# A change to a kernel

A Trainium2 kernel in Tile. Each change is traced through the code before it is run; then its result is given, and at the end why.

## The inputs

From the reference program:

~~~python
D_MODEL = 2048
BATCH = 1
SEQ = 256
DEPTH = 1
GRID_W = 64
CTX_LEN = 256
N_MIXERS = 2
S5_GROUP = 16
S5_GROUPS = D_MODEL // S5_GROUP
S5_STATE = 64
S5_DT_MIN = 0.001
S5_DT_MAX = 0.1
HG_HEADS = 16
HG_DK = D_MODEL // HG_HEADS
HG_DV = D_MODEL // HG_HEADS
HG_CHUNK = 32
MLP_HIDDEN = 4 * D_MODEL
NORM_EPS = 1e-6
kernel_name = "hybrid_s5_hgrn2_prefix_dit"
_drawn_inputs = setup_inputs
def setup_inputs(seed: int = 0) -> dict:
    key = jax.random.key(seed)
    ks = iter(jax.random.split(key, 32))
    d = D_MODEL
    n_s5 = (DEPTH + N_MIXERS - 1) // N_MIXERS
    n_hg = DEPTH // N_MIXERS
    f32 = jnp.float32
    def nrm(shape, scale):
        return scale * jax.random.normal(next(ks), shape, f32)
    def gain(shape):
        return 1.0 + 0.05 * jax.random.normal(next(ks), shape, f32)
    return {
        "x": nrm((BATCH, SEQ, d), 1.0),
        "c": nrm((BATCH, d), 1.0),
        "ctx": nrm((BATCH, CTX_LEN, d), 1.0),
        "c_ctx": nrm((d,), 1.0),
        "w_mod": nrm((DEPTH, d, 6 * d), 0.5 * d ** -0.5),
        "b_mod": nrm((DEPTH, 6 * d), 0.02),
        "norm_mix_pre": gain((DEPTH, d)),
        "norm_mix_post": gain((DEPTH, d)),
        "norm_mlp_pre": gain((DEPTH, d)),
        "norm_mlp_post": gain((DEPTH, d)),
        "w_mlp_in": nrm((DEPTH, d, MLP_HIDDEN), d ** -0.5),
        "w_mlp_out": nrm((DEPTH, MLP_HIDDEN, d), MLP_HIDDEN ** -0.5),
        "s5_a_re": -0.5 + nrm((n_s5, 2, S5_GROUPS, S5_STATE), 0.01),
        "s5_a_im": math.pi * jnp.arange(S5_STATE, dtype=f32) + nrm((n_s5, 2, S5_GROUPS, S5_STATE), 0.01),
        "s5_log_dt": jax.random.uniform(next(ks), (n_s5, 2, S5_GROUPS), f32,
                                        math.log(S5_DT_MIN), math.log(S5_DT_MAX)),
        "s5_b_re": nrm((n_s5, 2, S5_GROUPS, S5_STATE, S5_GROUP), (2 * S5_GROUP) ** -0.5),
        "s5_b_im": nrm((n_s5, 2, S5_GROUPS, S5_STATE, S5_GROUP), (2 * S5_GROUP) ** -0.5),
        "s5_c_re": nrm((n_s5, 2, S5_GROUPS, S5_GROUP, S5_STATE), S5_STATE ** -0.5),
        "s5_c_im": nrm((n_s5, 2, S5_GROUPS, S5_GROUP, S5_STATE), S5_STATE ** -0.5),
        "s5_d": nrm((n_s5, d), 1.0),
        "s5_w_glu": nrm((n_s5, d, 2 * d), d ** -0.5),
        "hg_w_in": nrm((n_hg, d, 5 * d), d ** -0.5),
        "hg_lb_raw": nrm((2, n_hg, HG_HEADS * HG_DK), 0.1),
        "hg_o_norm": gain((n_hg, d)),
        "hg_w_out": nrm((n_hg, d, d), d ** -0.5),
    }
def setup_inputs(seed=0):
    import zlib
    import numpy as np
    out = dict(_drawn_inputs(seed))
    spreads = {}
    factors = {'ctx': 95.424,
     'c_ctx': 166.944,
     'norm_mix_pre': 3.328,
     'norm_mix_post': 3.592,
     'norm_mlp_pre': 3.552,
     'norm_mlp_post': 3.723,
     's5_a_re': 200.0,
     's5_a_im': 4.012,
     's5_log_dt': 4.585,
     's5_b_re': 4.807,
     's5_b_im': 4.799,
     's5_c_re': 4.79,
     's5_c_im': 4.796}
    for name, (base, spread) in spreads.items():
        noise = np.random.default_rng([zlib.crc32(name.encode()), seed]).standard_normal(out[name].shape)
        drawn = base * np.exp(spread * noise) if base else spread * noise
        out[name] = __import__('jax').numpy.asarray(drawn.astype(out[name].dtype))
    for name, factor in factors.items():
        out[name] = (out[name] * factor).astype(out[name].dtype)
    return out
~~~

## The kernel

This version passes the check below. Parts that the changes do not touch are left out, as marked.

~~~python
import math
from contextlib import ExitStack
import concourse.bass as bass
import concourse.tile as tile
from concourse import mybir
from concourse._compat import with_exitstack
F32 = mybir.dt.float32
F32R = mybir.dt.float32r
AF = mybir.ActivationFunctionType
ALU = mybir.AluOpType
PSUM = bass.MemoryType.PSUM
D = 2048
T = 256
G = 128
H = 16
P = 64
L = 8
C = T // L
HID = 4 * D
KT = D // 128
NQ = 4
GQ = G // NQ
BQ = GQ // 8
EPS = 1e-6
RAWBUFS = 3
UNITS = (6, 6, 4)
PI = math.pi
MAGIC = 12582912.0
SIN_LIM = 3.1415925
TWO_PI = (6.28125, 1.9350051879882812e-3, 3.019915981956753e-7)
class Done(Exception):
    pass
class Plan:
    def __init__(self, start):
        self.free = dict(start)
        self.tasks = []
        self.rings = {}
    def ring(self, name, slots):
        self.rings[name] = ([], sorted(slots), [])
    def add(self, eng, dur, fn, after=(), prio=0, take=(), give=(), lag=0.25):
        t = dict(eng=eng, dur=dur, fn=fn, prio=prio, take=take, give=give, lag=lag, n=len(self.tasks), ready=0.0, kids=[], wait=0)
        for a in after:
            p, l = a if isinstance(a, tuple) else (a, None)
            if l is None:
                l = (0.0 if eng == "PE" else 0.13) if p["eng"] == eng and eng != "SP" else p["lag"]
            p["kids"].append((t, l))
            t["wait"] += 1
        for r in take:
            self.rings[r][2].append(t)
        self.tasks.append(t)
        return t
    def run(self, verbose=None, dry=False):
        cand = {e: [] for e in self.free}
        for t in self.tasks:
# ... lines 55 to 91 left out
def body(tc, nc, I, O, dbg=None):
    ctx = ExitStack()
    with ctx:
        _body(ctx, tc, nc, I, O, dbg or {})
def _body(ctx, tc, nc, I, O, dbg):
    V, S, A, PE, GP = nc.vector, nc.sync, nc.scalar, nc.tensor, nc.gpsimd
    ctx.enter_context(tc.manual_schedule())
    def tt(eng, out, a, b, op):
        eng.tensor_tensor(out=out, in0=a, in1=b, op=op)
    mark = dbg.get("mark", lambda l: None)
    def act(out, in_, f=AF.Copy, **kw):
        A.activation(out=out, in_=in_, func=f, **kw)
    const = ctx.enter_context(tc.tile_pool(name="const", bufs=1))
    rawp = ctx.enter_context(tc.tile_pool(name="raw", bufs=1))
    RB = RAWBUFS
    ident = const.tile([128, 128], F32, name="ident")
    selh = const.tile([128, 128], F32, name="selh")
    m8 = const.tile([128, 8], F32, name="m8")
    sel4 = const.tile([128, 4], F32, name="sel4")
    cst = const.tile([128, 2 * KT + 30], F32, name="cst")
    epst = const.tile([128, 1], F32, name="epst")
    bcol = const.tile([128, 3, 16], F32, name="bcol")
    evg = const.tile([128, 512], F32, name="evg")
    shc = const.tile([128, 4, 4], F32, name="shc")
# ... lines 116 to 120 left out
    def kitem(kind, kt):
        return (("k", kind, kt), I["wk"][kt * 128:(kt + 1) * 128, (kind - 2) * D:(kind - 1) * D], [128, D])
# ... lines 123 to 141 left out
    if limit:
        items = [it for it in items if it[0][0] in limit]
    order = {it[0]: n for n, it in enumerate(items)}
    def load_to(n):
        while nload[0] < min(n, len(items)):
            key, src, shape = items[nload[0]]
            t = rawp.tile([128, 2048], F32, tag="raw", bufs=RB, name="raw")
# ... lines 149 to 157 left out
    def take(key):
        load_to(order[key] + 1)
        return loaded.pop(key)
    def done(key):
        load_to(order[key] + 1 + RB)
    pzt = ExitStack()
    zt = pzt.enter_context(tc.tile_pool(name="zt", bufs=1, side="right"))
    xz = [zt.tile([128, 2048], F32, name=f"xz{q}") for q in range(NQ)]
    NB = G // 8
    unit_of, first_of = [], []
    for n, nb in enumerate(UNITS):
        first_of.append(len(unit_of))
        unit_of += [n] * nb
    GUM = max(UNITS) * 8
    p1 = ExitStack()
    with p1:
        sb = p1.enter_context(tc.tile_pool(name="s5", bufs=1))
        pp = p1.enter_context(tc.tile_pool(name="ps5", bufs=1, space=PSUM))
        def pst(tag, bufs, name=None):
            return pp.tile([128, 512], F32, tag=tag, bufs=bufs, name=name or tag)
        Qr = sb.tile([128, NB, L, 8], F32, name="Qr")
        Qi = sb.tile([128, NB, L, 8], F32, name="Qi")
        Pr = sb.tile([128, NB, L, 8], F32, name="Pr")
        Pn = sb.tile([128, NB, L, 8], F32, name="Pn")
        ARS = sb.tile([128, 5, 2, 2, G], F32, name="ARS")
        rb = sb.tile([128, 3, G], F32, name="rb")
        rs = sb.tile([128, 64], F32, name="rs")
        dd = sb.tile([64, 32, H], F32, name="dd")
        vecs = {}
        nbg = [0]
        bct = {}
        def load_bc(n, b):
            bct[n, b] = sb.tile([128, 2, 8, H], F32, tag="bc" + n, bufs=2, name="bc" + n)
            S.dma_start(bct[n, b].rearrange("p r g h -> p r (g h)"), I["bc"][b, 0 if n == "b" else 1])
        pre = ExitStack()
        sq = pre.enter_context(tc.tile_pool(name="pre", bufs=1))
        are = sq.tile([128, G], F32, name="are")
        aim = sq.tile([128, G], F32, name="aim")
        ldt = sq.tile([128, G], F32, name="ldt")
        cc = sq.tile([128, KT, 2], F32, name="cc")
        m16 = sq.tile([64, H], F32, name="m16")
        dcol = sq.tile([64, 32], F32, name="dcol")
        selr = sq.tile([128, 128], F32, name="selr")
        sels = sq.tile([128, 32], F32, name="sels")
# ... lines 202 to 204 left out
        S.dma_start(cc, I["cond"])
        S.dma_start(sels, I["sels"])
        for q in range(NQ):
            S.dma_start(xz[q].rearrange("p (g i c) -> p g i c", g=GQ, i=2), I["xs"][:, q * GQ:(q + 1) * GQ])
        for n in "bsc":
            load_bc(n, 0)
        S.dma_start(ident, I["ident"])
        S.dma_start(selr, I["selr"])
        load_to(RB)
        for dst, src in ((m8, "m8"), (selh, "selh"), (rb, "rb"), (m16, "m16"), (dcol, "dcol"), (bcol, "bcol"), (sel4, "sel4")):
            S.dma_start(dst, I[src])
        V.memset(cst, 0.0)
        V.memset(epst, EPS)
        def tmp(name, shape=None):
            return sq.tile(shape or [128, G], F32, name=name)
# ... lines 220 to 223 left out
        V.tensor_tensor(out=xr, in0=are, in1=dt, op=ALU.mult)
        V.tensor_tensor(out=xi, in0=aim, in1=dt, op=ALU.mult)
        th, ex = tmp("th"), tmp("ex")
        act(th, xr, AF.Tanh, scale=0.5)
        act(ex, xr, AF.Exp)
        nr = tmp("nr")
        V.tensor_scalar(out=nr, in0=xi, scalar1=1.0 / (2 * PI), scalar2=MAGIC, op0=ALU.mult, op1=ALU.add)
        V.tensor_scalar(out=nr, in0=nr, scalar1=-MAGIC, scalar2=None, op0=ALU.add)
        for k in TWO_PI:
            V.scalar_tensor_tensor(out=xi, in0=nr, scalar=-k, in1=xi, op0=ALU.mult, op1=ALU.add)
        V.tensor_scalar(out=xi, in0=xi, scalar1=SIN_LIM, scalar2=-SIN_LIM, op0=ALU.min, op1=ALU.max)
        sn, sh = tmp("sn"), tmp("sh")
        act(sn, xi, AF.Sin)
        act(sh, xi, AF.Sin, scale=0.5)
        act(cst[:, 0:2 * KT], cc.rearrange("p k i -> p (k i)"), AF.Silu)
        mark('rms')
        ssum = pst("tr", 2, "ssum")
        for q in range(NQ):
            for b in range(BQ):
                s2 = sq.tile([128, 512], F32, tag="s2", bufs=6, name="s2")
# ... lines 244 to 247 left out
        V.scalar_tensor_tensor(out=e1, in0=ex, scalar=1.0, in1=th, op0=ALU.add, op1=ALU.mult)
        V.tensor_scalar(out=ep_, in0=e1, scalar1=1.0, scalar2=None, op0=ALU.add)
        V.tensor_tensor(out=sh, in0=sh, in1=sh, op=ALU.mult)
        V.tensor_tensor(out=sh, in0=sh, in1=ep_, op=ALU.mult)
        V.scalar_tensor_tensor(out=nre, in0=sh, scalar=-2.0, in1=e1, op0=ALU.mult, op1=ALU.add)
        li = tmp("li")
        V.tensor_tensor(out=li, in0=ep_, in1=sn, op=ALU.mult)
# ... lines 255 to 257 left out
        def g8(a):
            return a.rearrange("p (b g) -> p b g", g=8)
        V.tensor_scalar(out=pr[:, :, 0], in0=g8(nre), scalar1=1.0, scalar2=None, op0=ALU.add)
        V.tensor_copy(pi[:, :, 0], g8(li))
        def cmul(eng, o, a, b, conj=False):
            n = o[0].shape
            t = cm[eng][:, :, 0] if len(n) == 3 else cm[eng][:, :, :n[2]]
            tt(eng, o[0], a[0], b[0], ALU.mult)
            tt(eng, t, a[1], b[1], ALU.mult)
            tt(eng, o[0], o[0], t, ALU.add if conj else ALU.subtract)
            tt(eng, o[1], a[1], b[0], ALU.mult)
            tt(eng, t, a[0], b[1], ALU.mult)
            tt(eng, o[1], o[1], t, ALU.subtract if conj else ALU.add)
        def at(z, j):
            return z[0][:, :, j], z[1][:, :, j]
        def span(z, i, j):
            return z[0][:, :, i:j], z[1][:, :, i:j]
        def rept(z, j, n):
            return tuple(w[:, :, j:j + 1].to_broadcast([128, NB, n, 8]) for w in z)
        p_, q_ = (pr, pi), (qr, qi)
        cmul(V, at(p_, 1), at(p_, 0), at(p_, 0))
        cmul(V, at(p_, 3), at(p_, 1), at(p_, 1))
        cmul(GP, at(p_, 2), at(p_, 0), at(p_, 1))
        cmul(GP, span(p_, 4, 8), span(p_, 0, 4), rept(p_, 3, 4))
        den, t0, t1 = tmp("den"), tmp("t0"), tmp("t1")
        V.tensor_tensor(out=den, in0=are, in1=are, op=ALU.mult)
        V.tensor_tensor(out=t0, in0=aim, in1=aim, op=ALU.mult)
        V.tensor_tensor(out=den, in0=den, in1=t0, op=ALU.add)
        V.reciprocal(out=den, in_=den)
        V.tensor_tensor(out=t0, in0=nre, in1=are, op=ALU.mult)
        V.tensor_tensor(out=t1, in0=li, in1=aim, op=ALU.mult)
        V.tensor_tensor(out=t0, in0=t0, in1=t1, op=ALU.add)
        V.tensor_tensor(out=qr[:, :, 0], in0=g8(t0), in1=g8(den), op=ALU.mult)
        V.tensor_tensor(out=t0, in0=li, in1=are, op=ALU.mult)
        V.tensor_tensor(out=t1, in0=nre, in1=aim, op=ALU.mult)
        V.tensor_tensor(out=t0, in0=t1, in1=t0, op=ALU.subtract)
        V.tensor_tensor(out=qi[:, :, 0], in0=g8(t0), in1=g8(den), op=ALU.mult)
        cmul(V, at(q_, 1), at(q_, 0), at(p_, 0), True)
        cmul(V, span(q_, 2, 4), span(q_, 0, 2), rept(p_, 1, 2), True)
        cmul(V, span(q_, 4, 8), span(q_, 0, 4), rept(p_, 3, 4), True)
        for dst, src in ((Qr, qr), (Qi, qi)):
            act(dst[0:64], src[0:64, :, ::-1])
            act(dst[64:128], src[64:128])
        sr = sq.tile([128, 64], F32, name="sr")
        V.tensor_reduce(out=sr, in_=ssum.rearrange("p (a b) -> p b a", a=8), axis=mybir.AxisListType.X, op=ALU.add)
        sr2 = pst("tr", 2, "sr2")
        PE.matmul(sr2[:, :64], selr, sr, start=True, stop=True)
        act(rs, sr2[:, :64], AF.Sqrt, scale=1.0 / D, bias=epst)
        sqr = [tmp(f"sq{n}") for n in range(3)]
        for m in range(5):
            ar, ai = ARS[:, m, 0], ARS[:, m, 1]
# ... lines 309 to 318 left out
            V.tensor_scalar(out=ai[:, 0], in0=ai[:, 1], scalar1=-1.0, scalar2=None, op0=ALU.mult)
        V.reciprocal(out=rs, in_=rs)
        for dst, src, sg_ in ((Pr, pr, 1.0), (Pn, pi, -1.0)):
            act(dst[0:64], src[0:64], scale=sg_)
            act(dst[64:128], src[64:128, :, ::-1], scale=sg_)
        tt(GP, dd, dcol.unsqueeze(2).to_broadcast([64, 32, H]), m16.unsqueeze(1).to_broadcast([64, 32, H]), ALU.mult)
        pre.close()
        lp_ = p1.enter_context(tc.tile_pool(name="lp", bufs=1))
        wk = p1.enter_context(tc.tile_pool(name="wk", bufs=1))
        drp = p1.enter_context(tc.tile_pool(name="drp", bufs=1, space=bass.MemoryType.DRAM))
        sk = wk.tile([128, L, 4, H], F32, name="sk")
        cbd = [wk.tile([128, 8, 2, 32], F32, name=f"cbd{n}") for n in range(2)]
        for t in cbd:
            GP.memset(t, 0.0)
        plan = Plan(dbg.get("start", {"DVE": 29.0, "ACT": 33.0, "Pool": 30.0, "PE": 29.0, "SP": 26.0}))
        add = plan.add
        for name, cap in (("ada", 1), ("ev", 1), ("bcb", 2), ("bcs", 2), ("bcc", 2), ("s1e", 2), ("s2e", 1), ("sd", 1), ("cbd", 2),
                          ("k1", 1), ("e", 2), ("et", 2), ("tr", 2), ("st", 2), ("v", 2), ("yv", 1), ("sk", 1), ("W", 1), ("it", 1),
                          ("ctx", 1), ("lat", 2), ("dx", 4), ("sp", 2), ("z", 1), ("t", 1)):
            plan.ring(name, [0.0] * cap)
        plan.ring("raw", [])
        plan.rings["bcb"][1].pop(), plan.rings["bcs"][1].pop(), plan.rings["bcc"][1].pop()
        def dve(n):
            return (n * 1.04 + 66) / 1e3
        PR = dict(ada=1, T=2, st=3, V=1, W=2, om=0, E=10, D=5, D0=30, gate=0, sums="Pool", spsum="Pool")
        PR.update(dbg.get("pr", {}))
        SE = V if PR["sums"] == "DVE" else GP
        SPE = V if PR["spsum"] == "DVE" else GP
# ... lines 347 to 353 left out
        def a_mm(q, i):
            mark(f"ada a{q} {i}")
            w = take(("a", q, i))
            if i == 0:
                adab["a"] = pst("ada", 1)
            for e in range(2):
                kt = 2 * i + e
                for j in range(4):
                    PE.matmul(adab["a"][32 * j:32 * j + 32, :256], cst[:, 2 * kt:2 * kt + 32],
                              w[:, e, j // 2, (j % 2) * 256:(j % 2) * 256 + 256], start=(kt == 0), stop=(kt == KT - 1))
        def k_mm(kind, kt):
            mark(f"ada k{kind} {kt}")
            w = take(("k", kind, kt))
            if kt == 0:
                adab["k"] = pst("ada", 1)
            for j in range(4):
                PE.matmul(adab["k"][32 * j:32 * j + 32, :], cst[:, 2 * kt:2 * kt + 32], w[:, j * 512:(j + 1) * 512],
                          start=(kt == 0), stop=(kt == KT - 1))
        def vec_ev(q):
            mark(f"vec {q}")
            adab["ev"] = sb.tile([128, 256], F32, tag="ev", bufs=1, name="ev")
            act(adab["ev"], adab["a"][:, :256])
        def vec_tr(q):
            mark(f"vec {q}")
            adab["vp"] = pst("ada", 1, "vp")
            for k in range(2):
                PE.transpose(adab["vp"][:, k * 128:k * 128 + 128], adab["ev"][:, k * 128:k * 128 + 128], ident)
        def vec_mask(q):
            mark(f"vec {q}")
            adab["r2"] = r2 = sb.tile([128, 2, 2, 2, 2, 8], F32, tag="r2", bufs=1, name="r2")
            tv = adab["vp"][:, :256].rearrange("p (c k j i) -> p k i j c", c=2, k=2, j=2)
            for k in range(2):
                for i2 in range(2):
                    V.tensor_tensor(out=r2[:, k, i2], in0=tv[:, k, i2].unsqueeze(3).to_broadcast([128, 2, 2, 8]),
                                    in1=m8.unsqueeze(1).unsqueeze(1).to_broadcast([128, 2, 2, 8]), op=ALU.mult)
        def vec_sel(q):
            mark(f"vec {q}")
            PE.matmul(adab["vp"][:, 256:384], selh, adab["r2"].rearrange("p k i j c g -> p (k i j c g)"), start=True, stop=True)
        def vec_fin(q):
            mark(f"vec {q}")
            vec = sb.tile([128, 2, GQ, 2], F32, tag="vec", bufs=2, name="vec")
            ov = adab["vp"][:, 256:384].rearrange("p (k i g) -> p k g i", k=2, i=2)
            bq = rb[:, :, q * GQ:(q + 1) * GQ].unsqueeze(3)
            for k in range(2):
                V.tensor_tensor(out=vec[:, k], in0=ov[:, k], in1=bq[:, k].to_broadcast([128, GQ, 2]), op=ALU.add)
            V.scalar_tensor_tensor(out=vec[:, 1], in0=vec[:, 1], scalar=1.0,
                                   in1=bq[:, 2].to_broadcast([128, GQ, 2]), op0=ALU.add, op1=ALU.mult)
            vecs[q] = vec
        def row_ev():
            mark("row")
            act(evg, adab["k"])
        def col_mm():
            mark("col")
            adab["cp"] = pst("ada", 1, "cp")
            for m in range(4):
                PE.matmul(adab["cp"][:, m * 4:m * 4 + 4], evg[:, m * 128:(m + 1) * 128], sel4, start=True, stop=True)
        def col_fin():
            mark("col")
            V.tensor_tensor(out=shc.rearrange("p m j -> p (m j)"), in0=adab["cp"][:, :16], in1=bcol[:, 0], op=ALU.add)
# ... lines 413 to 434 left out
        ut = {}
        def xn_blk(b):
            mark(f"xn {b}")
            x = xz[b // BQ].rearrange("p (g c) -> p g c", g=GQ)[:, (b % BQ) * 8:(b % BQ) * 8 + 8]
            tt(GP, x, x, rs.unsqueeze(1).to_broadcast([128, 8, 64]), ALU.mult)
        def u_blk(b, eng):
            mark(f"u {b}")
            q, g0 = b // BQ, (b % BQ) * 8
            x = xz[q].rearrange("p (a c) -> p a c", c=C)[:, 2 * g0:2 * g0 + 16]
            for k, op in ((1, ALU.mult), (0, ALU.add)):
                v = vecs[q][:, k].rearrange("p g i -> p (g i)")[:, 2 * g0:2 * g0 + 16].unsqueeze(2).to_broadcast([128, 16, C])
                tt(eng, x, x, v, op)
        for b in range(NB):
            t = add("Pool", 1.13, lambda b=b: xn_blk(b), prio=3 + b)
            on_v = b < 2
            ut[b] = add("DVE" if on_v else "Pool", 1.2 if on_v else 2.3, lambda b=b, e=V if on_v else GP: u_blk(b, e), [t, vect[b // BQ]],
                        prio=0 if on_v else 2 + b)
        est, ett, bcl = {}, {}, {}
# ... lines 453 to 455 left out
        def e_sums(b):
            mark(f"E {b}")
            Bv = bct.pop(("b", b))
            s1 = ew.tile([128, L, 8], F32, tag="s1e", bufs=2, name="s1e")
            tt(SE, s1, Qr[:, b], Qi[:, b], ALU.add)
            s2 = ew.tile([128, 2, 8, H], F32, tag="s2e", bufs=1, name="s2e")
            tt(SE, s2[:, 0], Bv[:, 0], Bv[:, 1], ALU.add)
            tt(SE, s2[:, 1], Bv[:, 0], Bv[:, 1], ALU.subtract)
            est[b] = Bv, s1, s2
        def c_diag(b):
            mark(f"cbd {b}")
            Cv = bct.pop(("s", b))
            act(cbd[b % 2][0:64, :, :, 0:H], Cv[0:64].rearrange("p r g h -> p g r h"))
            act(cbd[b % 2][64:128, :, :, H:], Cv[64:128].rearrange("p r g h -> p g r h"))
        def e_op(b, hf, k):
# ... lines 471 to 474 left out
            if k == 0:
                est[b, hf] = (ew.tile([128, 4, L, H], F32, tag="k1e", bufs=1, name="k1"),
                              ew.tile([128, 2, 4, L, H], F32, tag="e", bufs=2, name="e"))
# ... lines 478 to 483 left out
        def e_tr(b, hf, r):
            mark(f"T {b}{hf}")
            e = est[b, hf][1]
            est["ps"] = pst("tr", 2)
            for gi in range(4):
                PE.transpose(est["ps"][:, gi * 128:(gi + 1) * 128], e[:, r, gi].rearrange("p s h -> p (s h)"), ident)
            est["ps", b, hf, r] = est["ps"]
        def e_ev(b, hf, r):
            mark(f"T {b}{hf}")
            if r == 0:
                ett[b, hf] = ew.tile([128, 4, 2, 128], F32, tag="et", bufs=2, name="et")
            act(ett[b, hf][:, :, r, :], est.pop(("ps", b, hf, r)).rearrange("p (g c) -> p g c", g=4))
        def strip(b, hf):
            mark(f"strip {b}{hf}")
            e = est[b, hf][1]
            est["st", b, hf] = st = pst("st", 2)
            for j in range(4):
                for r in range(2):
                    PE.matmul(st[32 * j:32 * j + 32, :128], cbd[b % 2][:, hf * 4 + j, r], e[:, r, j].rearrange("p s h -> p (s h)"),
                              start=(r == 0), stop=(r == 1))
        def strip_ev(b, hf):
            mark(f"strip {b}{hf}")
            lp = 2 * (b % 2) + hf
            act(sk[:, :, lp], est.pop(("st", b, hf))[:, :128].rearrange("p (s h) -> p s h", h=H))
        wst, wdt = {}, {}
        def w_tr(b2, hs):
            mark(f"W {b2}")
            wst["ps", b2, hs] = ps = pst("st", 2, "wps")
            for si in range(4):
                s = hs * 4 + si
                PE.transpose(ps[:64, si * 128:si * 128 + 128], sk[:, s].rearrange("p l h -> p (l h)"), ident)
        def w_view(b2, hs):
            return wst["ps", b2, hs][:64].rearrange("p (s j f h) -> p f j s h", s=4, j=4, f=2)
        def w_ev(b2, hs):
            mark(f"W {b2}")
            v = w_view(b2, hs)
            if hs == 0:
                wst[b2] = W = wk.tile([64, 4, 15, H], F32, tag="W", bufs=1, name="W")
                act(W[:, :, 14:10:-1], v[:, 0])
                act(W[:, :, 7:3:-1], v[:, 1])
            else:
                W = wst[b2]
                act(W[:, :, 10:7:-1], v[:, 0, :, 0:3])
                act(W[:, :, 3::-1], v[:, 1])
        def w_diag(b2):
            mark(f"W {b2}")
            W = wst[b2]
            V.tensor_tensor(out=W[:, :, 7], in0=w_view(b2, 1)[:, 0, :, 3], in1=W[:, :, 7], op=ALU.add)
            V.tensor_tensor(out=W[:, :, 7], in0=dd[:, b2 * 4:b2 * 4 + 4], in1=W[:, :, 7], op=ALU.add)
        def w_out(b2):
            mark(f"W {b2}")
            wdt[b2] = wd = drp.tile([H, 16, 240], F32, tag="wd", bufs=8, name="wd")
            for lp in range(4):
                S.dma_start(wd[:, lp * 4:lp * 4 + 4], wst[b2][16 * lp:16 * lp + 16].rearrange("p j t h -> p j (t h)"))
        itab = {}
        def load_it(b2):
            mark(f"it {b2}")
            itab[b2] = it = lp_.tile([128, 16, 128], F32, tag="it", bufs=1, name="it")
            for s in range(L):
                S.dma_start(it[16 * s:16 * s + 16], wdt[b2][:, :, (7 - s) * H:(7 - s) * H + 128])
        vst = {}
        def views(un):
            return tuple(w[:, :C * 16 * UNITS[un]].rearrange("p (k r g) -> p k r g", k=C, r=2) for w in vst[un])
        def v_mm(b, hf):
            mark(f"V {b}{hf}")
            q = b // BQ
            u = xz[q].rearrange("p (g i c) -> p g i c", g=GQ, i=2)
            et = ett.pop((b, hf))
            vst["ps", b, hf] = ps = pst("v", 2)
            pv = ps.rearrange("p (g r k) -> p g r k", g=4, r=2)
            for gi in range(4):
                ug = u[:, (b % BQ) * 8 + hf * 4 + gi]
                for d, uu in ((0, ug[:, ::-1, :]), (1, ug[:, ::-1, ::-1])):
                    for r in range(2):
                        PE.matmul(pv[64 * d:64 * d + 64, gi, r, :], et[:, gi, r, 64 * d:64 * d + 64], uu, start=True, stop=True)
        def v_ev(b, hf):
            mark(f"V {b}{hf}")
            un = unit_of[b]
            if b == first_of[un] and hf == 0:
                vst[un] = (lp_.tile([128, C * 2 * GUM], F32, tag="ctx", bufs=1, name="ctx"),
                           lp_.tile([128, C * 2 * GUM], F32, tag="lat", bufs=2, name="lat"))
            cx, lt = views(un)
            pv = vst.pop(("ps", b, hf)).rearrange("p (g r k) -> p k r g", g=4, r=2)
            gu = (b - first_of[un]) * 8 + hf * 4
            act(cx[:, :, :, gu:gu + 4], pv[:, 0:32])
            act(lt[:, 1:, :, gu:gu + 4], pv[:, 32:63])
        def step_op(un, k, n, m, prev, cur, out):
# ... lines 571 to 573 left out
            if k == 0:
                vst["t"] = wk.tile([128, 4 * 4 * GUM], F32, tag="t", bufs=1, name="t")
            tv = vst["t"][:, :n * 4 * gu].rearrange("p (n k r g) -> p n k r g", n=n, k=2, r=2)
            if k == 0 and n == 1:
                V.tensor_tensor(out=tv[:, 0], in0=ARS[:, m, :, :, gs], in1=prev[:, 0].unsqueeze(1).to_broadcast([128, 2, 2, gu]), op=ALU.mult)
            elif k == 0:
                w = [128, n, 2, 2, gu]
                V.tensor_tensor(out=tv, in0=ARS[:, m, :, :, gs].unsqueeze(1).to_broadcast(w), in1=prev.unsqueeze(2).to_broadcast(w), op=ALU.mult)
            elif k == 1:
                V.tensor_tensor(out=cur, in0=cur, in1=tv[:, :, 0], op=ALU.add)
            else:
                V.tensor_tensor(out=out, in0=cur, in1=tv[:, :, 1, ::-1], op=ALU.add)
        def steps(un, n, m, sel, t, last=False):
            gu = UNITS[un] * 8
            for k in range(3):
                give = (("t",) if k == 2 else ()) + (("ctx",) if last and k == 2 else ())
                t = [add("DVE", dve(n * gu * (4 if k == 0 else 2)), lambda k=k: step_op(un, k, n, m, *sel()), t, prio=0, give=give, take=('t',) if k == 0 else (), lag=0.13)]
            return t
        dst_, dtab, spt, yb = {}, {}, {}, {}
        def d_sums(b):
            mark(f"D {b}")
            Cv = bct.pop(("c", b))
            s1 = wk.tile([128, L, 8], F32, tag="s1d", bufs=1, name="s1d")
            tt(SE, s1, Pr[:, b], Pn[:, b], ALU.subtract)
            s2 = wk.tile([128, 2, 8, H], F32, tag="s2d", bufs=1, name="s2d")
            tt(SE, s2[:, 0], Cv[:, 0], Cv[:, 1], ALU.add)
            tt(SE, s2[:, 1], Cv[:, 1], Cv[:, 0], ALU.subtract)
            dst_[b] = Cv, s1, s2
        def d_op(b, hf, f):
            mark(f"D {b}{hf}")
            Cv, s1, s2 = dst_[b]
            hs = slice(hf * 4, hf * 4 + 4)
            n = [128, L, 4, H]
            if f == 0:
                dtab[b, hf] = wk.tile([128, 3, L, 4, H], F32, tag="dx", bufs=4, name="dx")
            p, c = ((s1, Cv[:, 0]), (Pn[:, b], s2[:, 0]), (Pr[:, b], s2[:, 1]))[f]
            tt(V, dtab[b, hf][:, f], p[:, :, hs].unsqueeze(3).to_broadcast(n), c[:, hs].unsqueeze(1).to_broadcast(n), ALU.mult)
        def sp_copy(b):
            mark(f"sp {b}")
            un = unit_of[b]
            lt = views(un)[1]
            gu = (b - first_of[un]) * 8
            spt[b] = sp = lp_.tile([128, 3, 8, C], F32, tag="sp", bufs=2, name="sp")
            act(sp[0:64, 0:2], lt[0:64, :, :, gu:gu + 8].rearrange("p c r g -> p r g c"))
            act(sp[64:128, 0:2], lt[64:128, ::-1, :, gu:gu + 8].rearrange("p c r g -> p r g c"))
        def sp_sum(b):
            mark(f"sp {b}")
            tt(SPE, spt[b][:, 2], spt[b][:, 0], spt[b][:, 1], ALU.add)
        def out_mm(b):
            mark(f"out {b}")
            b2, w = divmod(b, 2)
            sp, it = spt.pop(b), itab[b2]
            if w == 0:
                yb[b2] = pst("yv", 1, "y")
            u = xz[b // BQ].rearrange("p (g i c) -> p g i c", g=GQ, i=2)
            yv = yb[b2][:, 256 * w:256 * w + 256].rearrange("p (t e h) -> p t e h", e=2, h=H)
            for gi in range(8):
                j, e = divmod(gi, 2)
                o = yv[32 * j:32 * j + 32, :, e, :]
                dx = dtab[b, gi // 4]
                PE.matmul(o, u[:, (b % BQ) * 8 + gi, 0, :], it[:, w * 8 + gi, :].rearrange("p (t h) -> p t h", h=H), start=True, stop=False)
                for f, k in ((0, 2), (1, 0), (2, 1)):
                    PE.matmul(o, sp[:, k, gi, :], dx[:, f, :, gi % 4, :], start=False, stop=(f == 2))
        def gelu(b2):
            mark(f"z {b2}")
            yb["z", b2] = wk.tile([128, 512], F32, tag="z", bufs=1, name="z")
            act(yb["z", b2], yb[b2], AF.Gelu_apprx_tanh)
        def z_tr(b2):
            mark(f"z {b2}")
            u = xz[b2 // 2].rearrange("p (g i c) -> p g i c", g=GQ, i=2)
            V.transpose(out=u[:, (b2 % 2) * 16:(b2 % 2) * 16 + 16, 1, :], in_=yb["z", b2].rearrange("p (t c) -> p t c", c=32))
        epl = ExitStack()
        ew = epl.enter_context(tc.tile_pool(name="ew", bufs=1))
        itt, evt = {}, {}
        for b in range(NB):
# ... lines 649 to 653 left out
            for hf in range(2):
# ... lines 655 to 661 left out
                for r in range(2):
                    tps.append(add("PE", 0.45, lambda b=b, h=hf, r=r: e_tr(b, h, r), [o[3 + r]] + tps, prio=PR["T"], take=("tr",)))
                    evs.append(add("ACT", 0.52, lambda b=b, h=hf, r=r: e_ev(b, h, r), [tps[r]] + [(x, 0.0) for x in evs], prio=0,
                                   take=("et",) if r == 0 else (), give=("tr",)))
                sm = add("PE", 0.55, lambda b=b, h=hf: strip(b, h), [o[4], cb] + tps, prio=PR["st"], take=("st",), give=("e",) + (("cbd",) if hf else ()))
                lp = 2 * (b % 2) + hf
# ... lines 668 to 691 left out
                        def sel(un=un, m=m, a=lo + i * st, e=lo + i * st + (n - 1) * st + 1, st=st):
                            cx, lt = views(un)
                            cur = cx[:, a + (1 << m):e + (1 << m):st]
                            return cx[:, a:e:st], cur, lt[:, 0:1] if m == 4 else cur
                        t = steps(un, n, m, sel, t, m == 4)
                for k in range(1, C):
                    def sel(un=un, k=k):
                        lt = views(un)[1]
                        return lt[:, k - 1:k], lt[:, k:k + 1], lt[:, k:k + 1]
# ... lines 701 to 727 left out
    keep = ctx.enter_context(tc.tile_pool(name="keep", bufs=1, reuse_waits="tile"))
    whl = ctx.enter_context(tc.tile_pool(name="whl", bufs=1, reuse_waits="tile"))
    xn = [keep.tile([128, D], F32, name=f"xn{t}") for t in range(2)]
    G2 = keep.tile([128, D], F32, name="G2")
    sc2 = keep.tile([128, 4, 4], F32, name="sc2")
    ones = keep.tile([128, 128], F32, name="ones")
    st = keep.tile([128, 2, 16], F32, name="st")
    rsd = keep.tile([128, 2, 4], F32, name="rsd")
    V.memset(ones, 1.0)
    def split(key, lo_eng=V):
        mark(f"split {key[0]}")
        w = take(key)
        hi = whl.tile([128, 2048], F32R, tag="hi", bufs=2, name="hi")
        lo = whl.tile([128, 2048], F32R, tag="lo", bufs=2, name="lo")
        w = w if len(w.shape) == 2 else (w.rearrange("p a b -> p (a b)") if len(w.shape) == 3 else w.rearrange("p a b c -> p (a b c)"))
        act(hi, w)
        tt(lo_eng, lo, w, hi.bitcast(F32), ALU.subtract)
        done(key)
        return hi, lo
    def ahead(keys, split=split):
        nxt = split(keys[0])
        for n in range(len(keys)):
            cur, nxt = nxt, split(keys[n + 1]) if n + 1 < len(keys) else None
            yield keys[n], cur
    def acc_item(key, acc):
        mark("acc")
        kt = key[2]
        w = take(key)
        if kt == 0:
            V.tensor_scalar(out=acc, in0=w, scalar1=cst[:, 0:1], scalar2=None, op0=ALU.mult)
        else:
            V.scalar_tensor_tensor(out=acc, in0=w, scalar=cst[:, 2 * kt:2 * kt + 1], in1=acc, op0=ALU.mult, op1=ALU.add)
        done(key)
    def rstd(t, dst, n):
        V.tensor_reduce(out=dst, in_=st[:, t, 0:n], axis=mybir.AxisListType.X, op=ALU.add)
        act(dst, dst, AF.Sqrt, scale=1.0 / D, bias=epst)
        V.reciprocal(out=dst, in_=dst)
    p2 = ExitStack()
    with p2:
        gl = p2.enter_context(tc.tile_pool(name="glu", bufs=1, reuse_waits="tile"))
        pg = p2.enter_context(tc.tile_pool(name="psg", bufs=1, space=PSUM, reuse_waits="tile"))
        zh = gl.tile([128, KT, T], F32R, name="zh")
        zl = gl.tile([128, KT, T], F32R, name="zl")
        yg = [gl.tile([128, D], F32, name=f"yg{t}") for t in range(2)]
        G1 = gl.tile([128, D], F32, name="G1")
        acc = gl.tile([128, D], F32, name="acc")
        mark("zsplit")
        for q in range(NQ):
            z = xz[q].rearrange("p (g i c) -> p g i c", g=GQ, i=2)[:, :, 1, :]
            h_ = zh[:, q * BQ:(q + 1) * BQ].rearrange("p b (t c) -> p (b t) c", c=32)
            l_ = zl[:, q * BQ:(q + 1) * BQ].rearrange("p b (t c) -> p (b t) c", c=32)
            act(h_, z)
            V.tensor_tensor(out=l_, in0=z, in1=h_.bitcast(F32), op=ALU.subtract)
        for t in range(2):
            S.dma_start(xn[t], I["xn"][t])
        def gate(dst, kind, rows):
            for j in range(4):
                sl = slice(j * 512, (j + 1) * 512)
                bg_ = gl.tile([128, 2, 512], F32, tag="bg", bufs=1, name="bg")
                S.dma_start(bg_, I["gate"][kind][:, sl].unsqueeze(0).to_broadcast([128, 2, 512]))
                ps = pg.tile([128, 512], F32, tag=f"gl{j}", bufs=2, name="gps")
                rows(ps, j, sl)
                V.tensor_tensor(out=dst[:, sl], in0=ps, in1=bg_[:, 0], op=ALU.add)
                V.tensor_tensor(out=dst[:, sl], in0=dst[:, sl], in1=bg_[:, 1], op=ALU.mult)
        gs = ahead([("g", ps, i) for ps in range(4) for i in range(KT // 2)])
        for ps in range(4):
            bank = [pg.tile([128, 512], F32, tag=f"gl{k}", bufs=2, name=f"gl{k}") for k in range(4)]
            for i in range(KT // 2):
                _, (hi, lo) = next(gs)
                mark(f"glu {ps}")
                for e in range(2):
                    kt = 2 * i + e
                    f, l = kt == 0, kt == KT - 1
                    for t in range(2):
                        zz = slice(t * 128, t * 128 + 128)
                        for k in range(2):
                            wv = slice((2 * e + k) * 512, (2 * e + k + 1) * 512)
                            PE.matmul(bank[2 * t + k], zh[:, kt, zz], hi[:, wv], start=f, stop=False)
                        for k in range(2):
                            wv = slice((2 * e + k) * 512, (2 * e + k + 1) * 512)
# ... lines 808 to 818 left out
            for t in range(2):
                sg = gl.tile([128, 512], F32, tag="sg", bufs=2, name="sg")
# ... lines 821 to 827 left out
        h2pool = h2p.enter_context(tc.tile_pool(name="h2", bufs=1, side="right", reuse_waits="tile"))
        h2h = h2pool.tile([128, KT, T], F32R, name="h2h")
        h2l = h2pool.tile([128, KT, T], F32R, name="h2l")
        cp = pg.tile([128, 512], F32, tag="gl0", bufs=2, name="cp")
# ... lines 832 to 834 left out
        V.tensor_tensor(out=sc2.rearrange("p m j -> p j m"), in0=cp[:, 0:32:2].rearrange("p (j m) -> p j m", m=4),
                        in1=bcol[:, 1].rearrange("p (m j) -> p j m", j=4), op=ALU.add)
        V.scalar_tensor_tensor(out=s2f, in0=s2f, scalar=1.0, in1=bcol[:, 2], op0=ALU.add, op1=ALU.mult)
# ... lines 838 to 844 left out
        for kt in range(KT):
            j, m = divmod(kt, 4)
            tp = pg.tile([128, 512], F32, tag=f"gl{1 + kt % 3}", bufs=2, name="tp")
            for t in range(2):
                PE.transpose(tp[:, t * 128:t * 128 + 128], yg[t][:, kt * 128:kt * 128 + 128], ident)
            hf = gl.tile([128, T], F32, tag="hf", bufs=2, name="hf")
# ... lines 851 to 853 left out
    pz = ctx.enter_context(tc.tile_pool(name="psm", bufs=1, space=PSUM, reuse_waits="tile"))
    ml = ctx.enter_context(tc.tile_pool(name="mlp", bufs=1, reuse_waits="tile"))
    hid = ml.tile([128, HID // 128, T], F32, name="hid")
    pacc = ExitStack()
    with pacc:
        pa = pacc.enter_context(tc.tile_pool(name="pacc", bufs=1, reuse_waits="tile"))
        acc = pa.tile([128, D], F32, name="acc2")
        for (_, nt), (hi, lo) in ahead([("1", n) for n in range(HID // 128)]):
            mark("mlp1")
            hi, lo = (a.rearrange("p (k n) -> p k n", k=KT) for a in (hi, lo))
            ps = pz.tile([128, 512], F32, tag="m1", bufs=3, name="m1")[:, :T]
# ... lines 865 to 868 left out
            r = pa.tile([128, T], F32, tag="r", bufs=2, name="r")
# ... lines 870 to 874 left out
        for j in range(4):
            sl = slice(j * 512, (j + 1) * 512)
            bg_ = pa.tile([128, 2, 512], F32, tag="bg", bufs=1, name="bg2")
            S.dma_start(bg_, I["gate"][1][:, sl].unsqueeze(0).to_broadcast([128, 2, 512]))
            ps = pz.tile([128, 512], F32, tag="m1", bufs=3, name="gps2")
# ... lines 880 to 883 left out
    mo = ctx.enter_context(tc.tile_pool(name="mo", bufs=1, reuse_waits="tile"))
    og = [mo.tile([128, D], F32, name=f"og{t}") for t in range(2)]
    def w2_item(nh, i):
        w = split(("2", nh, i))
        hh = mo.tile([128, 2, T], F32R, tag="hh", bufs=2, name="hh")
        hl = mo.tile([128, 2, T], F32R, tag="hl", bufs=2, name="hl")
        act(hh, hid[:, 2 * i:2 * i + 2])
        V.tensor_tensor(out=hl, in0=hid[:, 2 * i:2 * i + 2], in1=hh.bitcast(F32), op=ALU.subtract)
        return w + (hh, hl)
    ws = ahead([(nh, i) for nh in range(2) for i in range(HID // 256)], lambda k: w2_item(*k))
    for nh in range(2):
        bank = [pz.tile([128, 512], F32, tag=f"o{k}", bufs=1, name=f"o{k}") for k in range(4)]
        for i in range(HID // 256):
            _, (hi, lo, hh, hl) = next(ws)
            mark("mlp2")
            for e in range(2):
                f, l = i == 0 and e == 0, i == HID // 256 - 1 and e == 1
                for t in range(2):
                    zz = slice(t * 128, t * 128 + 128)
                    for a, w, ff, ll in ((hh, hi, f, False), (hh, lo, False, False), (hl, hi, False, l)):
                        for k in range(2):
                            PE.matmul(bank[2 * t + k], a[:, e, zz], w[:, e * 1024 + k * 512:e * 1024 + k * 512 + 512], start=ff, stop=ll)
        mark("oev")
        for t in range(2):
            for k in range(2):
                sl = slice(nh * 1024 + k * 512, nh * 1024 + k * 512 + 512)
                n = nh * 2 + k
                jk = mo.tile([128, 512], F32, tag="jk", bufs=2, name="jk")
# ... lines 912 to 921 left out
def layout(inp):
    import numpy as np
    f = {k: np.asarray(v) for k, v in inp.items()}
    ca = np.ascontiguousarray
    def sg(a):
        return a[0].reshape(C, L, G, H).transpose(1, 3, 2, 0).reshape(128, G, C)
    o = {}
    o["xs"] = ca(np.stack([sg(f["x"]), sg(f["ctx"])], axis=2))
    o["a_re"] = ca(f["s5_a_re"][0].transpose(0, 2, 1).reshape(128, G))
    o["a_im"] = ca(f["s5_a_im"][0].transpose(0, 2, 1).reshape(128, G))
    o["log_dt"] = ca(np.repeat(f["s5_log_dt"][0], P, axis=0))
    br, bi = (f[k][0].transpose(0, 2, 1, 3).reshape(128, G, H) for k in ("s5_b_re", "s5_b_im"))
    cr, ci = (f[k][0].transpose(0, 3, 1, 2).reshape(128, G, H) for k in ("s5_c_re", "s5_c_im"))
    o["bc"] = ca(np.stack([br, bi, cr, ci], axis=1).reshape(128, 2, 2, 16, 8 * H).transpose(3, 1, 0, 2, 4))
    o["cond"] = ca(np.stack([f["c"][0].reshape(KT, 128).T, f["c_ctx"].reshape(KT, 128).T], axis=2))
    d = f["s5_d"][0].reshape(8, 4, 4, H).transpose(1, 3, 0, 2)
    o["dcol"] = ca(d.reshape(64, 32))
    bm = f["b_mod"][0].reshape(6, D)
    rb = np.stack([bm[0], bm[1], f["norm_mix_pre"][0]], axis=0).reshape(3, G, H).transpose(2, 0, 1)
    o["rb"] = ca(np.tile(rb, (L, 1, 1)))
    bc = np.stack([bm[3], bm[4], f["norm_mlp_pre"][0]], axis=0).reshape(3, 4, 4, 128)
    o["bcol"] = ca(bc.transpose(3, 0, 2, 1).reshape(128, 3, 16))
    o["gate"] = ca(np.stack([bm[2], f["norm_mix_post"][0], bm[5], f["norm_mlp_post"][0]]).reshape(2, 2, D))
    o["xn"] = ca(f["x"][0].reshape(C, 2, 4, D).transpose(1, 2, 0, 3).reshape(2, 128, D))
    wm = f["w_mod"][0]
    o["wa"] = ca(wm[:, :2 * D].reshape(KT // 2, 2, 128, 2, NQ, 512).transpose(4, 0, 2, 1, 3, 5))
    o["wk"] = ca(wm[:, 2 * D:])
    o["wg"] = ca(f["s5_w_glu"][0].reshape(KT // 2, 2, 128, 2, 4, 512).transpose(4, 0, 2, 1, 3, 5))
    o["w1"] = ca(f["w_mlp_in"][0].reshape(KT, 128, HID // 128, 128).transpose(2, 1, 0, 3))
    o["w2"] = ca(f["w_mlp_out"][0])
    r = np.arange(128)
    o["ident"] = np.eye(128, dtype=np.float32)
    o["sels"] = ((r[:, None] // H == np.arange(32)[None, :])).astype(np.float32)
    o["selr"] = (r[:, None] % 32 == r[None, :] // H).astype(np.float32)
    o["selh"] = (r[:, None] % H == r[None, :] % H).astype(np.float32)
    o["m8"] = (r[:, None] // H == np.arange(8)[None, :]).astype(np.float32)
    o["m16"] = (r[:64, None] % H == np.arange(H)[None, :]).astype(np.float32)
    o["sel4"] = (r[:, None] == 32 * np.arange(4)[None, :]).astype(np.float32)
    return o
def unlayout(o):
    import numpy as np
    return np.ascontiguousarray(o.reshape(2, 4, C, D).transpose(2, 0, 1, 3).reshape(1, T, D))
def kernel(**inputs):
    import numpy as np
    import concourse.bacc as bacc
    from concourse.bass_utils import run_bass_kernel_spmd
    arrays = layout(inputs)
    nc = bacc.Bacc("TRN2", target_bir_lowering=False, num_devices=1)
    I = {k: nc.dram_tensor(k, a.shape, mybir.dt.from_np(a.dtype), kind="ExternalInput").ap() for k, a in arrays.items()}
    O = {"out": nc.dram_tensor("out_0_dram", (2, 128, D), F32, kind="ExternalOutput").ap()}
    with tile.TileContext(nc) as tc:
        body(tc, nc, I, O)
    r = run_bass_kernel_spmd(nc, [arrays], core_ids=[0])
    return unlayout(r.results[0]["out_0_dram"])
~~~

## The check

Each version is built for the chip and then run in the instruction-level simulator with its race detector on. The run must end, and the outputs must be finite and agree with the reference within bounds. A version can fail by a data race, a semaphore race, a deadlock, NaN or inf, wrong values, a read of memory that it has not written, or a refusal by the build. The simulator fills memory that was never written with NaN and refuses most reads of bytes that still belong to an earlier tile. Tile gives a tile its slot at its first write; tiles of one tag take their slots in the order in which the code first writes them, while other ready work may be reordered; a deadlock over slots is found when the kernel is built.

## Change 1, to the kernel above

~~~diff
--- before.py
+++ after.py
@@ -163,6 +163,7 @@
     pzt = ExitStack()
     zt = pzt.enter_context(tc.tile_pool(name="zt", bufs=1, side="right"))
     xz = [zt.tile([128, 2048], F32, name=f"xz{q}") for q in range(NQ)]
+    xv = [t.rearrange("p (i g c) -> p i g c", i=2, c=C) for t in xz]
     NB = G // 8
     unit_of, first_of = [], []
     for n, nb in enumerate(UNITS):
@@ -205,7 +206,7 @@
         S.dma_start(cc, I["cond"])
         S.dma_start(sels, I["sels"])
         for q in range(NQ):
-            S.dma_start(xz[q].rearrange("p (g i c) -> p g i c", g=GQ, i=2), I["xs"][:, q * GQ:(q + 1) * GQ])
+            S.dma_start(xz[q], I["xs"][q])
         for n in "bsc":
             load_bc(n, 0)
         S.dma_start(ident, I["ident"])
@@ -298,11 +299,13 @@
         for dst, src in ((Qr, qr), (Qi, qi)):
             act(dst[0:64], src[0:64, :, ::-1])
             act(dst[64:128], src[64:128])
-        sr = sq.tile([128, 64], F32, name="sr")
-        V.tensor_reduce(out=sr, in_=ssum.rearrange("p (a b) -> p b a", a=8), axis=mybir.AxisListType.X, op=ALU.add)
-        sr2 = pst("tr", 2, "sr2")
-        PE.matmul(sr2[:, :64], selr, sr, start=True, stop=True)
-        act(rs, sr2[:, :64], AF.Sqrt, scale=1.0 / D, bias=epst)
+        sr = sq.tile([128, C], F32, name="sr")
+        V.tensor_reduce(out=sr, in_=ssum.rearrange("p (a b) -> p b a", b=C), axis=mybir.AxisListType.X, op=ALU.add)
+        sr2 = [pst("tr", 2, "sr2") for i in range(2)]
+        for i in range(2):
+            PE.matmul(sr2[i][:, :C], selr[64 * i:64 * i + 64], sr[64 * i:64 * i + 64], start=True, stop=True)
+        for i in range(2):
+            act(rs[:, C * i:C * i + C], sr2[i][:, :C], AF.Sqrt, scale=1.0 / D, bias=epst)
         sqr = [tmp(f"sq{n}") for n in range(3)]
         for m in range(5):
             ar, ai = ARS[:, m, 0], ARS[:, m, 1]
@@ -435,14 +438,14 @@
         ut = {}
         def xn_blk(b):
             mark(f"xn {b}")
-            x = xz[b // BQ].rearrange("p (g c) -> p g c", g=GQ)[:, (b % BQ) * 8:(b % BQ) * 8 + 8]
-            tt(GP, x, x, rs.unsqueeze(1).to_broadcast([128, 8, 64]), ALU.mult)
+            x = xv[b // BQ][:, :, (b % BQ) * 8:(b % BQ) * 8 + 8]
+            tt(GP, x, x, rs.rearrange("p (i c) -> p i c", i=2).unsqueeze(2).to_broadcast([128, 2, 8, C]), ALU.mult)
         def u_blk(b, eng):
             mark(f"u {b}")
             q, g0 = b // BQ, (b % BQ) * 8
-            x = xz[q].rearrange("p (a c) -> p a c", c=C)[:, 2 * g0:2 * g0 + 16]
+            x = xv[q][:, :, g0:g0 + 8]
             for k, op in ((1, ALU.mult), (0, ALU.add)):
-                v = vecs[q][:, k].rearrange("p g i -> p (g i)")[:, 2 * g0:2 * g0 + 16].unsqueeze(2).to_broadcast([128, 16, C])
+                v = vecs[q][:, k].rearrange("p g i -> p i g")[:, :, g0:g0 + 8].unsqueeze(3).to_broadcast([128, 2, 8, C])
                 tt(eng, x, x, v, op)
         for b in range(NB):
             t = add("Pool", 1.13, lambda b=b: xn_blk(b), prio=3 + b)
@@ -547,12 +550,11 @@
         def v_mm(b, hf):
             mark(f"V {b}{hf}")
             q = b // BQ
-            u = xz[q].rearrange("p (g i c) -> p g i c", g=GQ, i=2)
             et = ett.pop((b, hf))
             vst["ps", b, hf] = ps = pst("v", 2)
             pv = ps.rearrange("p (g r k) -> p g r k", g=4, r=2)
             for gi in range(4):
-                ug = u[:, (b % BQ) * 8 + hf * 4 + gi]
+                ug = xv[q][:, :, (b % BQ) * 8 + hf * 4 + gi]
                 for d, uu in ((0, ug[:, ::-1, :]), (1, ug[:, ::-1, ::-1])):
                     for r in range(2):
                         PE.matmul(pv[64 * d:64 * d + 64, gi, r, :], et[:, gi, r, 64 * d:64 * d + 64], uu, start=True, stop=True)
@@ -625,13 +627,12 @@
             sp, it = spt.pop(b), itab[b2]
             if w == 0:
                 yb[b2] = pst("yv", 1, "y")
-            u = xz[b // BQ].rearrange("p (g i c) -> p g i c", g=GQ, i=2)
             yv = yb[b2][:, 256 * w:256 * w + 256].rearrange("p (t e h) -> p t e h", e=2, h=H)
             for gi in range(8):
                 j, e = divmod(gi, 2)
                 o = yv[32 * j:32 * j + 32, :, e, :]
                 dx = dtab[b, gi // 4]
-                PE.matmul(o, u[:, (b % BQ) * 8 + gi, 0, :], it[:, w * 8 + gi, :].rearrange("p (t h) -> p t h", h=H), start=True, stop=False)
+                PE.matmul(o, xv[b // BQ][:, 0, (b % BQ) * 8 + gi], it[:, w * 8 + gi, :].rearrange("p (t h) -> p t h", h=H), start=True, stop=False)
                 for f, k in ((0, 2), (1, 0), (2, 1)):
                     PE.matmul(o, sp[:, k, gi, :], dx[:, f, :, gi % 4, :], start=False, stop=(f == 2))
         def gelu(b2):
@@ -640,8 +641,7 @@
             act(yb["z", b2], yb[b2], AF.Gelu_apprx_tanh)
         def z_tr(b2):
             mark(f"z {b2}")
-            u = xz[b2 // 2].rearrange("p (g i c) -> p g i c", g=GQ, i=2)
-            V.transpose(out=u[:, (b2 % 2) * 16:(b2 % 2) * 16 + 16, 1, :], in_=yb["z", b2].rearrange("p (t c) -> p t c", c=32))
+            V.transpose(out=xv[b2 // 2][:, 1, (b2 % 2) * 16:(b2 % 2) * 16 + 16], in_=yb["z", b2].rearrange("p (t c) -> p t c", c=32))
         epl = ExitStack()
         ew = epl.enter_context(tc.tile_pool(name="ew", bufs=1))
         itt, evt = {}, {}
@@ -773,7 +773,7 @@
         acc = gl.tile([128, D], F32, name="acc")
         mark("zsplit")
         for q in range(NQ):
-            z = xz[q].rearrange("p (g i c) -> p g i c", g=GQ, i=2)[:, :, 1, :]
+            z = xv[q][:, 1]
             h_ = zh[:, q * BQ:(q + 1) * BQ].rearrange("p b (t c) -> p (b t) c", c=32)
             l_ = zl[:, q * BQ:(q + 1) * BQ].rearrange("p b (t c) -> p (b t) c", c=32)
             act(h_, z)
@@ -926,7 +926,7 @@
     def sg(a):
         return a[0].reshape(C, L, G, H).transpose(1, 3, 2, 0).reshape(128, G, C)
     o = {}
-    o["xs"] = ca(np.stack([sg(f["x"]), sg(f["ctx"])], axis=2))
+    o["xs"] = ca(np.stack([sg(f["x"]), sg(f["ctx"])], axis=1).reshape(128, 2, NQ, GQ * C).transpose(2, 0, 1, 3).reshape(NQ, 128, 2048))
     o["a_re"] = ca(f["s5_a_re"][0].transpose(0, 2, 1).reshape(128, G))
     o["a_im"] = ca(f["s5_a_im"][0].transpose(0, 2, 1).reshape(128, G))
     o["log_dt"] = ca(np.repeat(f["s5_log_dt"][0], P, axis=0))
~~~

### Trace

1. The hunks in order.
- H1: new views `xv[q]`, shape [128, 2, 32, 32] (i, g, c), over the tiles `xz[q]` of [128, 2048].
- H2: the load of `xz[q]` becomes a flat copy of `I["xs"][q]`.
- H3: `sr` shrinks to [128, 32], the reduce over `ssum` uses `b=C`, `sr2` becomes two tiles of tag "tr" (bufs 2), with two K=64 matmuls on partitions 0-63 and 64-127 and two Sqrt activations into halves of `rs`.
- H4: `xn_blk` and `u_blk` use `xv` with 4-D broadcasts of `rs` and `vecs[q]`.
- H5 to H8: `v_mm`, `out_mm`, `z_tr` and the zsplit read or write through `xv`.
- H9: host layout of `xs` becomes [NQ, 128, 2048], ordered (i, g, c).

2. H9, H2, H1. `np.stack(..., axis=1)` gives [128, 2, 128, 32]. The reshape to (128, 2, 4, 1024) splits G into q and 32 groups, the transpose puts q first. In `xs[q]`, column = i·1024 + g·32 + c. `xv` uses `"p (i g c)"` with i=2, c=32, so g = 2048/64 = 32 = GQ. Column 1024 + 5·32 + 3 of q=1 is ctx, group 37, chunk 3 on both sides. The DMA fills every byte of `xz[q]` before the first read through `xv`.

3. H3, what `ssum` holds. The loop `for q in range(NQ): for b in range(BQ):` makes 16 tiles `s2` of [128, 512]. The lines that fill `s2` and write `ssum` (244 to 247) are left out and the diff does not touch them. What is printed: `sels` is [128, 32] with `r // H == arange(32)`, so a product with it has 32 output partitions, row s (0 to 7) summing over h. `selr` is `r % 32 == r' // H` over 128 rows, so it adds four strips of 32 partitions. The old reduce read 512 columns as `(a b)` with a=8, b=64, that is 8 groups times (i, c). This fits each `s2` being one quarter of `xz[q]`, and four strips collecting the 16 pieces.

4. Do x and ctx still separate? In the new layout the quarters of `xz[q]` are: b=0 columns 0-511 (i=0, g 0-15), b=1 (i=0, g 16-31), b=2 columns 1024-1535 (i=1, g 0-15), b=3 (i=1, g 16-31). The new reduce has b=32, a = 512/32 = 16, which matches 16 groups times 32 chunks. The new matmuls take `sr[0:64]` for i=0 and `sr[64:128]` for i=1, which is right when the strip follows b, so strips 0 and 1 hold x and strips 2 and 3 hold ctx. If the strip followed q, each strip would mix x and ctx, and with ctx scaled by 95 the x norm would be far off. That index is in the omitted lines. Count under the b reading: 4 q × 2 strips × 16 groups × 16 h = 2048 = D, which agrees with `scale=1.0 / D`. The printed lines are consistent with this reading and contradict nothing.

5. H3, the matmul operands. For i=1, `selr[64:128]` and `sr[64:128]` both start at partition 64, output `sr2[1][:, :32]` starts at partition 0. The Trainium skill, "TensorE: Matmul & The Clock Gate", says the row position comes from where the two operands start, at 0, 32, 64 or 96. Both agree. Rows 64-127 of `selr` have `r % 32` running 0 to 31 twice, the same selection as rows 0-63. Each matmul has `start=True, stop=True`, so nothing accumulates onto old data.

6. Do the two row tiles collide? The Trainium skill, "PSUM — Partial Sum Buffer", says different row tiles must not write one bank at once. `sr2 = [pst("tr", 2, "sr2") for i in range(2)]` gives each its own [128, 512] fp32 tile, 2 KiB per partition, a full bank. Both are live together, so they sit in different banks.

7. Slots of tag "tr", bufs 2. First writes in code order: `ssum` takes slot 0, `sr2[0]` slot 1, `sr2[1]` needs slot 0 back. The last printed reader of `ssum` is the `tensor_reduce` into `sr`, which both matmuls already depend on. The reduce waits only on the `ssum` writes, which stand earlier in the TensorE stream. No cycle forms. Later `e_tr` tiles wait on the two Sqrt activations, issued before the plan's tasks. The plan's ring "tr" begins with two free slots as before, and Tile adds the real waits.

8. `rs`. `act(rs[:, 0:32], sr2[0][:, :32])` and `act(rs[:, 32:64], sr2[1][:, :32])` cover all 64 columns before `V.reciprocal(out=rs, in_=rs)`. Only the 32 written columns of each `sr2` are read, on 128 partitions since `selr` has 128 columns. Column order stays (i, c). Both activations are Sqrt, adjacent on ScalarE, with the same bias `epst`. The reduce has one PSUM input and an SBUF output.

9. H4. For b=0, `x = xv[0][:, :, 0:8]`, columns 0-255 and 1024-1279. For b=6, q=1, groups 16-23. For b=15, q=3, groups 24-31, ending at column 2047. Shape [128, 2, 8, 32], 512 elements as before. `rs` broadcast is (i, g step 0, c), matching. In `u_blk`, `vecs[q][:, k]` is [128, 32, 2] as (g, i), written by `vec_fin`. Rearranged to (i, g), sliced `g0:g0 + 8`, broadcast over c, it pairs the same value with each (g, i). Three free dims on GpSimd, SBUF operands only, and `vec_mask` already issues rank-4 operands on VectorE. The Trainium skill, "SBUF — State Buffer", describes a 4-D operand layout, and every later step here stays inside the row.

10. H5, H6. `ug = xv[q][:, :, g]` is [128, 2, 32], the i step now 1024 elements, reversed -1024, well inside a 16-bit step. The moving operand has 64 columns, equal to k = 512/(4·2) = 64 of `pv`. `out_mm` takes `xv[...][:, 0, g]`, 32 contiguous columns of x, matching the 32 output partitions.

11. H7, is ctx overwritten too early? `z_tr(b2)` writes `xv[b2 // 2][:, 1, 0:16]` or `16:32`, columns 1024-1535 or 1536-2047, the ctx half of groups belonging to blocks 2·b2 and 2·b2+1. Their readers are `v_mm` of those blocks, whose results feed `out_mm`, `gelu` and then `z_tr`. The set of (g, i) written is unchanged, and `out_mm` reads only i=0. The output [128, 16, 32] matches the input `(t c)` with c=32.

12. H8. `xv[q][:, 1]` is [128, 32, 32]. `h_` is 4 blocks × 8 × 32, also [128, 32, 32]. `z_tr(2q)` and `z_tr(2q+1)` write all 1024 columns before this read. Space shrinks by 128 bytes in `sr`, and PSUM tags are unchanged.

13. Weighing. No printed line gives a certain fault. What remains possible is wrong values if the omitted sum-of-squares lines or other omitted users of `xz` assume the old order, then a build refusal of the rank-4 GpSimd operands. The riskiest new access is the pair of row-tile matmuls, closed by the separate tiles in `sr2 = [pst("tr", 2, "sr2") for i in range(2)]` and by the reduce freeing `ssum` first. The version is expected to pass.

Verdict before the run: it passes the check (chance of passing: 77 in 100).

### Result

The version passed the check.

## Why change 1 passed

A near version failed with a data race:

~~~text
PsumBankConflict: PSUM bank conflict (core 0): PE WRITE(sr2_288) and the earlier PE WRITE(sr2_288) both use PSUM bank 1, partitions 0-31, and nothing orders them: the earlier instruction is PE instruction #17 and engine PE is only synchronized with PE instructions through #16. PSUM collision: two Tensor Engine matmuls from different row tiles (stationary operands at SBUF partitions 0 and 64, tiling mode 64x128) write the same PSUM bank quadrant (partitions 0-127 and 0-127) without ordering. The PE array runs different row tiles of one tiling mode concurrently; on trn2 this is NRT error 1004 (PSUM_COLLISION) at 4 or more fp32 columns per matmul and silently wrong sums at 1-2 columns.
[cut]
~~~

From that version to this one:

~~~diff
--- before.py
+++ after.py
@@ -302,8 +302,9 @@
         sr = sq.tile([128, C], F32, name="sr")
         V.tensor_reduce(out=sr, in_=ssum.rearrange("p (a b) -> p b a", b=C), axis=mybir.AxisListType.X, op=ALU.add)
-        sr2 = pst("tr", 2, "sr2")
+        sr2 = [pst("tr", 2, "sr2") for i in range(2)]
         for i in range(2):
-            PE.matmul(sr2[:, C * i:C * i + C], selr[64 * i:64 * i + 64], sr[64 * i:64 * i + 64], start=True, stop=True)
-        act(rs, sr2[:, :64], AF.Sqrt, scale=1.0 / D, bias=epst)
+            PE.matmul(sr2[i][:, :C], selr[64 * i:64 * i + 64], sr[64 * i:64 * i + 64], start=True, stop=True)
+        for i in range(2):
+            act(rs[:, C * i:C * i + C], sr2[i][:, :C], AF.Sqrt, scale=1.0 / D, bias=epst)
         sqr = [tmp(f"sq{n}") for n in range(3)]
         for m in range(5):
~~~

The riskiest new access is the pair of matmuls that form the two norms. `selr[64 * i:64 * i + 64]` and `sr[64 * i:64 * i + 64]` start at partition 0 for i=0 and at 64 for i=1, so they are different row tiles, and both write output partitions 0-127. The Trainium skill, "PSUM — Partial Sum Buffer", states the deciding rule: different row tiles must not access one bank at the same time, and software has to keep them apart.

`sr2 = [pst("tr", 2, "sr2") for i in range(2)]` keeps it right. Each tile is [128, 512] fp32, 2 KiB per partition, a whole bank, so `sr2[0][:, :C]` and `sr2[1][:, :C]` land in different banks. The second tile reuses the slot of `ssum`, whose last printed reader is the reduce into `sr` that both matmuls already need.

The near version wrote `sr2[:, C * i:C * i + C]` of one tile. Its message names two writes of `sr2_288` into bank 1 from stationary operands at partitions 0 and 64 with nothing ordering them; disjoint columns did not help. Message and skill agree on error 1004 at 4 or more fp32 columns, and these write 32 (chip: not run). The original kernel also had one `sr2`, but a single matmul over all 128 rows wrote it.

The trace in hindsight. Step 6 decided it, with step 7 closing the slot reuse. One claim is true but proves too little: step 9 says `vec_mask` "already issues rank-4 operands on VectorE" in support of `xn_blk` and `u_blk`, which is true of VectorE but closes nothing for GpSimd, where `xn_blk` and 14 of 16 `u_blk` calls run; the build's acceptance settles that. Steps 3 and 4 rested on the left-out lines that fill `s2` and `ssum`, guessing that the strip follows b; the matching values support that guess. Steps 7 and 11 leaned on left-out plan lines. The result settles both doubts of step 13 for the simulator.

To carry over. When one 128-row matmul is split into matmuls whose operands start at different partitions (0 and 64) and write the same output partitions, check that each has its own PSUM tile or that something orders their writes, since without ordering disjoint columns of one bank still collide. Then count the tag's slots again for the extra tile.
